# A change to a kernel

A Trainium2 kernel in Tile. Each change is traced through the code before it is run; then its result is given, and at the end why.

## The reference

~~~python
import jax, jax.numpy as jnp
from jax import lax
import numpy as np
D_MODEL = 1024
BATCH = 1
SEQ = 2048
DEPTH = 1
GRID_W = 64
HEAD_DIM = 64
A_HEADS = D_MODEL // (2 * HEAD_DIM)
A_KV_HEADS = A_HEADS // 4
A_WINDOW = 128
A_BLOCK = 128
B_HEADS = D_MODEL // (2 * HEAD_DIM)
B_KH_MAX = 8
B_KW = 16
D_FF = 4 * D_MODEL
EPS = 1e-6
A_WIDTH = A_HEADS * HEAD_DIM
A_KV_WIDTH = A_KV_HEADS * HEAD_DIM
B_WIDTH = B_HEADS * HEAD_DIM
IN_WIDTH = A_WIDTH + 2 * A_KV_WIDTH + 3 * B_WIDTH + 2 * D_MODEL
kernel_name = "hybrid_window_gqa_natten_gated_encoder"
def rms_norm(x, g):
    xf = x.astype(jnp.float32)
    var = jnp.mean(xf * xf, axis=-1, keepdims=True)
    return (xf * lax.rsqrt(var + EPS)).astype(x.dtype) * g
def alibi_slopes(n):
    return 2.0 ** (-8.0 * jnp.arange(1, n + 1, dtype=jnp.float32) / n)
def windowed_gqa(q, k, v, sink):
    b, s, _, d = q.shape
    nb = s // A_BLOCK
    grp = A_HEADS // A_KV_HEADS
    qb = q.reshape(b, nb, A_BLOCK, A_KV_HEADS, grp, d)
    pad = ((0, 0), (A_BLOCK, A_BLOCK), (0, 0), (0, 0))
    kp = jnp.pad(k, pad)
    vp = jnp.pad(v, pad)
    slopes = alibi_slopes(A_HEADS).reshape(A_KV_HEADS, grp)
    sink_f = sink.astype(jnp.float32).reshape(A_KV_HEADS, grp)
    scale = d ** -0.5
    def block(i):
        qi = qb[:, i]
        ki = lax.dynamic_slice_in_dim(kp, i * A_BLOCK, 3 * A_BLOCK, axis=1)
        vi = lax.dynamic_slice_in_dim(vp, i * A_BLOCK, 3 * A_BLOCK, axis=1)
        q_pos = i * A_BLOCK + jnp.arange(A_BLOCK)
        k_pos = (i - 1) * A_BLOCK + jnp.arange(3 * A_BLOCK)
        dist = jnp.abs(q_pos[:, None] - k_pos[None, :])
        valid = (dist <= A_WINDOW) & (k_pos[None, :] >= 0) & (k_pos[None, :] < s)
        sc = jnp.einsum('bqkgd,bskd->bkgqs', qi, ki).astype(jnp.float32) * scale
        sc = sc - slopes[:, :, None, None] * dist.astype(jnp.float32)
        sc = jnp.where(valid, sc, -jnp.inf)
        sink_col = jnp.broadcast_to(sink_f[None, :, :, None, None], sc.shape[:-1] + (1,))
        p = jax.nn.softmax(jnp.concatenate([sc, sink_col], axis=-1), axis=-1)[..., :-1]
        return jnp.einsum('bkgqs,bskd->bqkgd', p.astype(v.dtype), vi)
    out = lax.map(block, jnp.arange(nb))
    return jnp.moveaxis(out, 0, 1).reshape(b, s, A_WIDTH)
def neighborhood_attn(q, k, v, rpb):
    b, s, h, d = q.shape
    rows = s // GRID_W
    kh = min(B_KH_MAX, rows)
    qg = q.reshape(b, rows, GRID_W, h, d)
    kg = k.reshape(b, rows, GRID_W, h, d)
    vg = v.reshape(b, rows, GRID_W, h, d)
    cols = jnp.arange(GRID_W)
    col_start = jnp.clip(cols - B_KW // 2, 0, GRID_W - B_KW)
    col_idx = col_start[:, None] + jnp.arange(B_KW)[None, :]
    dc = col_idx - cols[:, None] + (B_KW - 1)
    rpb_f = rpb.astype(jnp.float32)
    scale = d ** -0.5
    def row(r):
        r0 = jnp.clip(r - kh // 2, 0, rows - kh)
        kr = lax.dynamic_slice_in_dim(kg, r0, kh, axis=1)
        vr = lax.dynamic_slice_in_dim(vg, r0, kh, axis=1)
        kn = kr[:, :, col_idx]
        vn = vr[:, :, col_idx]
        qr = lax.dynamic_index_in_dim(qg, r, axis=1, keepdims=False)
        sc = jnp.einsum('bchd,brckhd->bhcrk', qr, kn).astype(jnp.float32) * scale
        dr = r0 + jnp.arange(kh) - r + (B_KH_MAX - 1)
        bias = rpb_f[:, dr[:, None, None], dc[None, :, :]]
        sc = sc + jnp.transpose(bias, (0, 2, 1, 3))[None]
        p = jax.nn.softmax(sc.reshape(b, h, GRID_W, kh * B_KW), axis=-1)
        p = p.reshape(b, h, GRID_W, kh, B_KW).astype(v.dtype)
        return jnp.einsum('bhcrk,brckhd->bchd', p, vn)
    out = lax.map(row, jnp.arange(rows))
    return jnp.moveaxis(out, 0, 1).reshape(b, s, B_WIDTH)
def setup_inputs(seed: int = 0) -> dict:
    key = jax.random.key(seed)
    ks = jax.random.split(key, 14)
    f32 = jnp.float32
    def nrm(k, shape, scale):
        return jax.random.normal(k, shape, f32) * scale
    return {
        "x": nrm(ks[0], (BATCH, SEQ, D_MODEL), 1.0),
        "norm_mix": 1.0 + nrm(ks[1], (DEPTH, D_MODEL), 0.02),
        "w_in": nrm(ks[2], (DEPTH, D_MODEL, IN_WIDTH), D_MODEL ** -0.5),
        "b_gate": nrm(ks[3], (DEPTH, 2 * D_MODEL), 0.01),
        "sink": nrm(ks[4], (DEPTH, A_HEADS), 0.5),
        "rpb": nrm(ks[5], (DEPTH, B_HEADS, 2 * B_KH_MAX - 1, 2 * B_KW - 1), 0.1),
        "w_proj_a": nrm(ks[6], (DEPTH, A_WIDTH, D_MODEL), A_WIDTH ** -0.5),
        "w_proj_b": nrm(ks[7], (DEPTH, B_WIDTH, D_MODEL), B_WIDTH ** -0.5),
        "w_out": nrm(ks[8], (DEPTH, D_MODEL, D_MODEL), D_MODEL ** -0.5),
        "norm_mlp": 1.0 + nrm(ks[9], (DEPTH, D_MODEL), 0.02),
        "w_up": nrm(ks[10], (DEPTH, D_MODEL, D_FF), D_MODEL ** -0.5),
        "w_down": nrm(ks[11], (DEPTH, D_FF, D_MODEL), D_FF ** -0.5),
        "norm_final": 1.0 + nrm(ks[12], (D_MODEL,), 0.02),
    }
def reference(x, norm_mix, w_in, b_gate, sink, rpb, w_proj_a, w_proj_b, w_out,
              norm_mlp, w_up, w_down, norm_final):
    b, s, _ = x.shape
    sizes = [A_WIDTH, A_KV_WIDTH, A_KV_WIDTH, B_WIDTH, B_WIDTH, B_WIDTH, D_MODEL, D_MODEL]
    offsets = [int(o) for o in np.cumsum(sizes)[:-1]]
    for l in range(DEPTH):
        h = rms_norm(x, norm_mix[l])
        z = h @ w_in[l]
        q_a, k_a, v_a, q_b, k_b, v_b, g_a, g_b = jnp.split(z, offsets, axis=-1)
        y_a = windowed_gqa(q_a.reshape(b, s, A_HEADS, HEAD_DIM),
                           k_a.reshape(b, s, A_KV_HEADS, HEAD_DIM),
                           v_a.reshape(b, s, A_KV_HEADS, HEAD_DIM), sink[l])
        y_b = neighborhood_attn(q_b.reshape(b, s, B_HEADS, HEAD_DIM),
                                k_b.reshape(b, s, B_HEADS, HEAD_DIM),
                                v_b.reshape(b, s, B_HEADS, HEAD_DIM), rpb[l])
        gates = jax.nn.sigmoid((jnp.concatenate([g_a, g_b], axis=-1) + b_gate[l])
                               .astype(jnp.float32)).astype(x.dtype)
        merged = (gates[..., :D_MODEL] * (y_a @ w_proj_a[l])
                  + gates[..., D_MODEL:] * (y_b @ w_proj_b[l]))
        x = x + merged @ w_out[l]
        h2 = rms_norm(x, norm_mlp[l])
        x = x + jnp.square(jax.nn.relu(h2 @ w_up[l])) @ w_down[l]
    return rms_norm(x, norm_final)
_drawn_inputs = setup_inputs
def setup_inputs(seed=0):
    import zlib
    import numpy as np
    out = dict(_drawn_inputs(seed))
    spreads = {}
    factors = {'norm_mix': 8.0,
     'b_gate': 39.19,
     'sink': 8.0,
     'rpb': 6.998,
     'norm_mlp': 9.203,
     'norm_final': 8.252}
    for name, (base, spread) in spreads.items():
        noise = np.random.default_rng([zlib.crc32(name.encode()), seed]).standard_normal(out[name].shape)
        drawn = base * np.exp(spread * noise) if base else spread * noise
        out[name] = __import__('jax').numpy.asarray(drawn.astype(out[name].dtype))
    for name, factor in factors.items():
        out[name] = (out[name] * factor).astype(out[name].dtype)
    return out
~~~

## The kernel

This version passes the check below. Parts that the changes do not touch are left out, as marked.

~~~python
from contextlib import ExitStack, nullcontext
import concourse.bass as bass
import concourse.tile as tile
from concourse import mybir
from concourse.masks import make_identity
from concourse._compat import with_exitstack
F32 = mybir.dt.float32
F32R = mybir.dt.float32r
AF = mybir.ActivationFunctionType
ALU = mybir.AluOpType
PSUM = bass.MemoryType.PSUM
DRAM = bass.MemoryType.DRAM
D = 1024
S = 2048
HD = 64
AH = 8
BH = 8
FF = 4096
EPS = 1e-6
P = 128
KC = D // P
NB = 4
BT = 512
# ... lines 24 to 26 left out
O_QA, O_KA, O_VA, O_QB, O_KB, O_VB, O_GA, O_GB = 0, 512, 640, 768, 1280, 1792, 2304, 3328
# ... lines 28 to 74 left out
def encoder_layer(ctx, tc, x, norm_mix, w_in, b_gate, sink, rpb, w_pa, w_pb, w_out,
                  norm_mlp, w_up, w_down, norm_final, dist_a, mask_b, out):
    nc = tc.nc
    V, A, G, PE, SY = nc.vector, nc.scalar, nc.gpsimd, nc.tensor, nc.sync
    def pool(name, side=None, space=None, stack=None):
        kw = {"reuse_waits": "tile"} if space is not DRAM else {}
# ... lines 81 to 87 left out
    cp = pool("cp", side="left")
    cr = pool("cr", side="right")
# ... lines 90 to 96 left out
    def T(pl, shape, dt, tag, bufs):
        n_t[0] += 1
        pl = pl[tag] if isinstance(pl, dict) else pl
        return pl.tile(shape, dt, tag=tag, bufs=bufs, name=f"{tag}_{n_t[0]}")
# ... lines 101 to 103 left out
    bg = cp.tile([P, 24], F32, name="bg")
    sink_t = cp.tile([P, AH], F32, name="sink_t")
    power = cr.tile([P, 1], F32, name="power")
    G.memset(power, -0.5)
    warm = cp.tile([P, 1], F32, name="warm")
    G.memset(warm, 1.0)
# ... lines 110 to 116 left out
    ks_a = [dp.tile([2, P, S // 2], F32, name=f"ks_a{m}") for m in range(2)]
    vs_a = [dp.tile([2, P, 8, P], F32, name=f"vs_a{m}") for m in range(2)]
    qs_b = [dp.tile([2, P, 4, 4, P], F32, name=f"qs_b{t}") for t in range(4)]
    ks_b = [dp.tile([2, P, S], F32, name=f"ks_b{t}") for t in range(4)]
# ... lines 121 to 125 left out
    y_a = [dp.tile([256, S], F32, name=f"y_a{g}") for g in range(2)]
    y_b = [dp.tile([P, S], F32, name=f"y_b{t}") for t in range(4)]
    x2d = [dp.tile([BT, D], F32, name=f"x2d{b}") for b in range(NB)]
    tabs = [dp.tile([BH, T_ROWS * w], F32, name=f"tab{n}") for n, w in enumerate((24, 32, 24))]
# ... lines 130 to 135 left out
    def split_weights(raw, hl, eng):
        A.copy(hl[:, 0], raw)
        eng.tensor_tensor(out=hl[:, 1], in0=raw, in1=hl[:, 0].bitcast(F32), op=ALU.subtract)
    def slice_of(parts):
        return split_slice(load_slice(parts), V)
    def load_slice(parts):
        raw = T(wp, [P, KC, P], F32, "raw", 3)
        at = 0
        for ap, n in parts:
# ... lines 145 to 147 left out
    def split_slice(raw, eng=G):
        hl = T(wp, [P, 2, KC, P], F32R, "whl", 2)
        split_weights(raw, hl, eng)
        return hl
    def cols(w, c, n=P):
        return w[:, c : c + n]
    def mm3(ps, lh, ll, rh, rl, first, last):
        PE.matmul(ps, lh, rh, start=first, stop=False)
        PE.matmul(ps, lh, rl, start=False, stop=False)
        PE.matmul(ps, ll, rh, start=False, stop=last)
    def feature_tile(ps, hl, pages):
        hi, lo = pages
        for k in range(KC):
            mm3(ps, hl[:, 0, k, :], hl[:, 1, k, :], hi[k // 4][:, k % 4, :], lo[k // 4][:, k % 4, :],
                k == 0, k == KC - 1)
    last_dma = [None]
    def load_tile(pl, tag, bufs, rows):
# ... lines 165 to 171 stand in the diff
            half = t[:, n * 512 : (n + 1) * 512]
            if n and other is not None:
                V.tensor_tensor_reduce(out=other(), in0=half, in1=half, scale=1.0 / D if mean else 1.0, scalar=0.0,
                                       op0=ALU.mult, op1=ALU.add, accum_out=st[:, 1:2])
                continue
            A.activation(junk, half, AF.Square, scale=float(D) ** -0.5 if mean else 1.0, accum_out=st[:, n : n + 1])
# ... lines 178 to 185 stand in the diff
                A.activation(t, t, AF.Copy, scale=rstd_of(pl, t, jp, True, small, other))
# ... lines 187 to 195 stand in the diff
            last_dma[0] = SY.dma_start(dv[a][:, 8 * g : 8 * g + 8], h3[32 * a : 32 * a + 32]).ins
    def by_token(c):
        return c.rearrange("p (t a c) -> p t a c", t=4, a=4)
    def by_place(c):
        return c.rearrange("p (a t c) -> p t a c", t=4, a=4)
    def turned(ps, tiles, k):
        for t in range(4):
            PE.transpose(ps[:, t * P : (t + 1) * P], tiles[t][:, k * P : (k + 1) * P], ident)
    def add(eng, out, a, b, op=ALU.add):
        return eng.tensor_tensor(out=out, in0=a, in1=b, op=op).ins
    rounded = [None]
    def split(src, hi, lo, eng):
        rounded[0] = A.copy(hi, src).ins
        return eng.tensor_tensor(out=lo, in0=src, in1=hi.bitcast(F32), op=ALU.subtract).ins
    def mm3s(ps, lh, ll, rh, rl, first, last):
        PE.matmul(ps, lh, rh, start=first, stop=False, skip_group_check=True)
        PE.matmul(ps, lh, rl, start=False, stop=False, skip_group_check=True)
        PE.matmul(ps, ll, rh, start=False, stop=last, skip_group_check=True)
    def halves(t):
        return t[:, 0:2], t[:, 2:4]
    def ring(stack, tag, shape, dt, bufs, side="right"):
        pl = pool(f"r_{tag}", side=side, stack=stack)
        return lambda: T(pl, shape, dt, tag, bufs)
    PAGE = [P, 4, BT]
    xf = x[0]
    s_z = ExitStack()
    s_zp = ExitStack()
# ... lines 223 to 227 left out
    def zbank(pl, bufs=1):
        n_ps[0] += 1
        return pl.tile([P, 512], F32, tag="b", bufs=bufs, name=f"zb_{n_ps[0]}")
    s_h = ExitStack()
    in_page = {n: ring(s_h, f"zh{n}", PAGE, F32R, 2, "left") for n in (1, 2, 6, 3)}
    in_raw = ring(s_z, "zraw", PAGE, F32, 4, "left")
    s_x = ExitStack()
    xp = pools(s_x, "left", ("xin",), "x0")
    in_sum = ring(s_z, "zS", [P, 4, 256], F32, 2)
    in_v2 = ring(s_z, "zv2", [P, 1024], F32, 1)
    in_page[5] = ring(s_z, "zh5", PAGE, F32R, 2)
    in_c = ring(s_z, "zc", [P, BT], F32, 9)
    in_e = ring(s_z, "ze", [P, 2, BT], F32, 3)
    in_whl = ring(s_z, "zwhl", [P, 2, 4, 256], F32R, 3)
    s_kv = ExitStack()
    kvw = ring(s_kv, "kvw", [P, 4, 256], F32, 2)
    xp.update(pools(s_kv, "right", ("junk", "st"), "x0"))
# ... lines 245 to 249 left out
    def x_tiles(pl, b, bufs):
        out = []
        for t in range(4):
            xt = T(pl, [P, D], F32, "xin", bufs) if t < bufs else in_v2()
# ... lines 254 to 262 left out
    ORDER = (1, 2, 5, 6, 7, 4, 3)
    def in_weights(c, w):
        return [row_half(c, w, p) for p in range(2)]
    def left_parts(src, w, eng):
        hl = in_whl()[:, :, :, 0:w]
        last_part[0] = split(src, hl[:, 0], hl[:, 1], eng)
        return hl
    last_part = [None]
    def in_left(ws, w, skip=(), order=ORDER):
        a11, a21 = ws[0][:, :, 0:w], ws[0][:, :, w : 2 * w]
        a12, a22 = ws[1][:, :, 0:w], ws[1][:, :, w : 2 * w]
        def parts(src, eng):
            return left_parts(src, w, eng)
        s1, s2 = None, None
        for n in order:
            if n in skip:
                continue
            if n == 5:
                s1 = in_sum()[:, :, 0:w]
                add(V, s1, a21, a22)
            elif n == 6:
                add(V, a21, a11, a21, ALU.subtract)
                s2 = in_sum()[:, :, 0:w]
                add(V, s2, a22, a21, ALU.subtract)
            elif n == 3:
                add(V, a12, a12, s2, ALU.subtract)
            yield parts({1: a11, 2: a12, 5: s1, 6: s2, 7: a21, 4: a22, 3: a12}[n], V)
    def v_parts(col, b, vt, p2, v2):
# ... lines 291 to 303 left out
        hi, lo = (vv[(slice(None),) * z + (n,)] for n in range(2))
        A.copy(hi.bitcast(F32R), p2v)
        V.tensor_tensor(out=lo.bitcast(F32R), in0=p2v, in1=hi, op=ALU.subtract)
        return out
    def qk_parts(col, b, src, t2):
        th, tl = t2[:, 0], t2[:, 1]
        if O_QB <= col < O_VB:
            if col < O_KB:
                pv = src.rearrange("p (r j c) -> p j r c", r=8, j=4)
                hv, hr, lr = (flipped(t) for t in (th, th.bitcast(F32R), tl.bitcast(F32R)))
            else:
                pv = src.rearrange("p (q r x) -> p q r x", q=2, r=4)
                hv, hr, lr = (t.rearrange("p (q x r) -> p q r x", q=2, r=4)
                              for t in (th, th.bitcast(F32R), tl.bitcast(F32R)))
            A.copy(hr, pv)
            V.tensor_tensor(out=lr, in0=pv, in1=hv, op=ALU.subtract)
        else:
            scale = 1.0 if col == O_KA else 0.125
            A.activation(th.bitcast(F32R), src, AF.Copy, scale=scale)
            V.scalar_tensor_tensor(out=tl.bitcast(F32R), in0=src, scalar=scale, in1=th,
                                   op0=ALU.mult, op1=ALU.subtract)
        parts = [(e, t2[e * 64 : e * 64 + 64]) for e in range(2)]
        if col < O_KA:
            dst, h = qs_a[col // 256][b // 2], col // P % 2 * 2
            dst = dst.rearrange("(z p) h i q -> p z h (i q)", z=2)
            return [(dst[:, :, h + e, b % 2 * BT : (b % 2 + 1) * BT], t) for e, t in parts]
        if O_QB <= col < O_KB:
            dst = qs_b[(col - O_QB) // P]
            return [(dst[e].rearrange("(z p) b j q -> p z b (j q)", z=2)[:, :, b], t) for e, t in parts]
        dst, o = (ks_a[b // 2], b % 2 * BT) if col == O_KA else (ks_b[(col - O_KB) // P], b * BT)
        return [(dst[e].rearrange("(z p) t -> p z t", z=2)[:, :, o : o + BT], t) for e, t in parts]
# ... lines 335 to 354 left out
    def half_tanh(out, z, f):
        A.activation(out, z, AF.Tanh, scale=0.5, bias=bg[:, f : f + 1])
    def in_quad(c, w, lf, right, ybanks=ypool, zbanks=zpool):
# ... lines 358 to 360 left out
        for n in ORDER:
            hl, (rh, rl) = next(lf), right[n]
# ... lines 363 to 396 left out
    def in_seeded(c, w, lf, right, b0=0):
        x, y, z = [None] * 2, [None] * 2, [None] * 2
        u2, c22 = [None] * 2, [None] * 2
        for n in ORDER_3:
            hl, (rh, rl) = next(lf), right[n]
# ... lines 402 to 431 left out
    def scaled(out, ps, k):
        A.activation(out, ps, AF.Copy, scale=g_mix[:, k : k + 1])
    def scaled_less(out, ps, k, t):
        return V.scalar_tensor_tensor(out=out, in0=ps, scalar=g_mix[:, k : k + 1], in1=t, op0=ALU.mult,
                                      op1=ALU.subtract).ins
    gate_quads = [(O_GA + n * BT, 256) for n in range(4)]
    QUADS = [(O_KA, P), (O_QA, 256), (O_QB, 256), *gate_quads[:2], (O_KB, 256), (O_VB, 256), *gate_quads[2:]]
# ... lines 439 to 444 left out
    tiles = [x_tiles(xp, 0, 8), None]
    with nc.allow_non_contiguous_dma(reason="small per-feature vectors"):
# ... lines 447 to 451 left out
    tiles[1] = x_tiles(xp, 1, 8)
    ws1.append(row_half(*QUADS[1], 1))
    with tc.issue_after(last_dma[0]), nc.allow_non_contiguous_dma(reason="small per-feature vectors"):
        SY.dma_start(bg[:, 0:16], b_gate[0].rearrange("(k p) -> p k", p=P))
        SY.dma_start(sink_t, bcast(sink[0], AH))
    G.tensor_scalar(bg[:, 0:16], bg[:, 0:16], 0.5, 1.0, ALU.mult, ALU.mult)
    normalised(xp, tiles[0], other=in_c)
    right = {n: (in_page[n](), in_page[n]()) for n in (1, 2)}
# ... lines 460 to 471 left out
    normalised(xp, tiles[1], by_scalar=True, other=in_c)
# ... lines 473 to 490 left out
        right[n] = (in_page[n](), in_page[n]())
# ... lines 492 to 512 left out
        right[n] = (in_page[n](), in_page[n]())
# ... lines 514 to 543 left out
    def wo_parts(k, own):
        rows = [own(), own()]
# ... lines 546 to 550 left out
        def part(n, src):
            hi = in_c()
# ... lines 553 to 568 left out
    def own():
        return T(xp, [P, D], F32, "xin", 3)
    def h1_sums(k):
        lo, hi = own(), own()
# ... lines 573 to 613 left out
    for q in range(2, len(QUADS)):
# ... lines 615 to 629 left out
        if q == SECOND:
            right, b0 = right2, 2
# ... lines 632 to 636 left out
        lf = list(in_left(ws, QUADS[q][1], (1, 2) if q == 2 else (), ORDER if q == 2 else ORDER_3))
# ... lines 638 to 678 left out
    def load_ka(g, m, lo=0, hi=S // 2):
# ... lines 680 to 685 left out
    def attn_a(u, g, i):
        c0, c1 = (1 if i == 0 else 0), (2 if i == 15 else 3)
        lo, hi = c0 * P, c1 * P
# ... lines 689 to 709 left out
        A.activation(nm, mx, AF.Copy, scale=-1.0)
        V.tensor_tensor(out=es, in0=sink_t[:, 4 * g : 4 * g + 4], in1=mx, op=ALU.subtract)
# ... lines 712 to 714 left out
        V.tensor_tensor(out=sm, in0=sm, in1=es, op=ALU.add)
# ... lines 716 to 734 left out
        for c in range(c0, c1):
            pt = psum("pt", 2)
            for h in range(4):
                last = PE.transpose(pt[:, h * P : (h + 1) * P], s[:, h, c * P : (c + 1) * P], ident).ins
            marks.append(last)
            ph = T(ap_, [P, 512], F32R, "ph", 3)
            pl = T(ap_, [P, 512], F32R, "pl", 3)
# ... lines 742 to 757 left out
    def drive(units, live, last, ahead=2):
# ... lines 759 to 778 left out
    def in_chunks(ps, hl, pages):
        hi, lo = pages
# ... lines 781 to 802 left out
    def y_pages(b0):
        at, n = now[0], 0
        for b in (b0, b0 + 1):
            ypages[b] = [in_page[(6, 3, 1, 2)[b]]() for _ in range(2)]
            for g in range(2):
                h, l = (halves(t)[g] for t in ypages[b])
                SY.dma_start(l.bitcast(F32), y_a[g][:, b * BT : (b + 1) * BT].rearrange("(c p) t -> p c t", p=P))
                with tc.issue_after(casts[min(at + 3 + n + n // 2, len(casts) - 1)]):
                    A.copy(h, l.bitcast(F32))
                    V.tensor_tensor(out=l, in0=l.bitcast(F32), in1=h.bitcast(F32), op=ALU.subtract)
                n += 1
    casts, now, v_loads, q_loads = [], [0], [], []
    def load_z(f, b, i, tied=True):
        z = T(wp, [P, 2, BT], F32, "z", 4)
        u = now[0] // 4 + 2
        with tc.issue_after(v_loads[u]) if tied and u < len(v_loads) else nullcontext():
# ... lines 819 to 821 left out
    def proj_tiles(f):
# ... lines 823 to 827 left out
        for b in (0, 2):
            for i in range(2):
# ... lines 830 to 832 left out
                for j in range(2):
                    hi, lo = ypages[b + j]
                    ps = psum("mm", 1) if f + b < 8 else psum("s", 3)
                    for c in range(4):
                        cc = 4 * i + c
                        mm3(ps, hl[:, 0, cc, :], hl[:, 1, cc, :], hi[:, c], lo[:, c], c == 0, c == 3)
# ... lines 839 to 853 left out
    for n, g, m in ((4, 0, 0), (9, 0, 1), (14, 1, 1)):
        drive((attn_a(u, *units_a[u]) for u in range(at, n)), live, False)
        with tc.issue_after(began[n - 1]):
# ... lines 857 to 861 left out
    paced(fill, given, 84, 92, 12, last=True)
    del marks[:]
    flush(queue=SY)
    s_a.close()
    s_b = ExitStack()
    bp = pools(s_b, "right", ("masks", "kb0", "qb", "braw0", "stb", "biass0", "biass1", "biasl", "braw1", "kb1"), "b")
    bp.update(pools(s_b, "left", ("sb0", "sb1", "vb0", "vb1", "sb2", "vb2", "phb", "plb"), "b"))
    boff, bstart, btotal = bias_layout()
    n_raw, n_short = [0], [0]
    masks = T(bp, [P, btotal], mybir.dt.bfloat16, "masks", 1)
    with tc.issue_after(began[20]):
        SY.dma_start(masks, mask_b)
    jstart = {0: bstart[0], 1: bstart[2], 2: bstart[4]}
    def load_raw(h, jt):
        j = (0, 1, 3)[jt]
        w = B_W[j]
        raw = T(bp, [P, 512], F32, f"braw{(n_raw[0] + 1) % 2 if n_raw[0] > 1 else 0}", 1)[:, : 16 * w]
# ... lines 879 to 881 left out
        if n_raw[0] < 3:
            with tc.issue_after(began[20]):
                SY.dma_start(raw, src)
        else:
            G.dma_start(raw, src)
        return raw
    def make_bias_b(raw, jt):
# ... lines 889 to 891 left out
        t = T(bp, [P, 40 * w], F32, "biasl" if jt == 1 else f"biass{1 - n_short[0] % 2}", 1)
        for i in (0, 1, 3):
# ... lines 894 to 896 left out
            out, mask, rows = t[:, o : o + n], masks[:, jstart[jt] + o : jstart[jt] + o + n], raw[:, at : at + n]
            G.tensor_tensor(out=out.rearrange("p (q x r) -> p q x r", x=w, r=4),
                            in0=rows.rearrange("p (q r x) -> p q x r", x=w, r=4),
                            in1=mask.rearrange("p (q x r) -> p q x r", x=w, r=4), op=ALU.add)
        return t
    def load_k(h):
        k = T(bp, [P, 2, S], F32R, f"kb{h % 2}", 1)
        kd = ks_b[h // 2][h % 2]
        for to, src in ((k[:, 0], kd), (k[0:64, 1], kd[64:128]), (k[64:128, 1], kd[0:64])):
            behind_load = v_loads if h == 1 else q_loads
            with tc.issue_after(behind_load[-1]) if h else nullcontext():
                SY.dma_start(to.bitcast(F32), src)
            yield k
    def attn_b(n_u, h, j, k, bias):
# ... lines 911 to 913 left out
        q = T(bp, [P, 4, P], F32R, "qb", 3)
        q_loads.append(SY.dma_start(q.bitcast(F32), qs_b[t][e][:, :, j]).ins)
        yield
        v = T(bp, [P, 8, P], F32R, f"vb{n_u % 3}", 1)
        v_loads.append(SY.dma_start(v[: 4 * w].rearrange("p (b c) d -> p b (c d)", b=4).bitcast(F32),
                                    vs_b[t][4 * B_C0[j] : 4 * (B_C0[j] + w), :, e * 256 : e * 256 + 256]).ins)
        st = T(bp, [P, 4, 4], F32, "stb", 8)
# ... lines 921 to 923 left out
        for i in range(4):
# ... lines 925 to 931 left out
            si = T(bp, [P, 512], F32, f"sb{n_u % 3}", 4)
            V.tensor_tensor_reduce(out=si[:, :n], in0=ps[:, :n], in1=bias[:, o : o + n], scale=1.0, scalar=-3.0e38,
                                   op0=ALU.add, op1=ALU.max, accum_out=mx[:, i : i + 1])
            s.append(si)
        A.activation(nm, mx, AF.Copy, scale=-0.125)
        for i in range(4):
            n = B_NR[i] * w
            A.activation(s[i][:, :n], s[i][:, :n], AF.Exp, bias=nm[:, i : i + 1], scale=0.125,
                         accum_out=sm[:, i : i + 1])
        V.reciprocal(ri, sm)
        for i in range(4):
            n = B_NR[i] * w
            G.tensor_scalar(s[i][:, :n], s[i][:, :n], ri[:, i : i + 1], 0.5, ALU.mult, ALU.mult)
        yield
        po, first = [None], [True]
        def result(pair, kp, pieces, ph, pl):
# ... lines 948 to 950 left out
            for c, i0, ni, o in pieces:
                for z, src in enumerate((ph, pl)):
# ... lines 953 to 964 left out
        for pair in range(4):
            pt = psum("pt", 2)
            at, pieces = 0, []
            for c in (2 * pair, 2 * pair + 1):
                i0, ni = B_USE[c]
                for i in range(i0, i0 + ni):
                    rr = (4 * c - B_R0[i]) * w
                    last = PE.transpose(pt[:kp, at + (i - i0) * P : at + (i - i0 + 1) * P], s[i][:, rr : rr + kp], ident)
                pieces.append((c, i0, ni, at))
                at += ni * P
            marks.append(last.ins)
            ph = T(bp, [P, 512], F32R, "phb", 3)
            pl = T(bp, [P, 512], F32R, "plb", 3)
            casts.append(A.copy(ph[:kp, :at], pt[:kp, :at]).ins)
            V.tensor_tensor(out=pl[:kp, :at], in0=pt[:kp, :at], in1=ph[:kp, :at].bitcast(F32), op=ALU.subtract)
            if pair == 0:
                pieces.reverse()
            behind(lambda pair=pair, pieces=pieces, ph=ph, pl=pl: result(pair, kp, pieces, ph, pl))
    def all_b():
        order = [(h, j) for h in range(BH) for j in ((0, 3, 1, 2) if h == 0 else range(4))]
        tables = [(h, JT[j]) for h, j in order if j != 2]
# ... lines 986 to 988 left out
        for h in range(BH):
            k = k_next
            for n, j in enumerate((0, 3, 1, 2) if h == 0 else range(4)):
# ... lines 992 to 1002 left out
    def ahead_of(units, n):
# ... lines 1004 to 1008 left out
        yield from ready
    units = ahead_of(all_b(), 1)
    drive((next(units) for _ in range(15)), live, False)
# ... lines 1012 to 1016 left out
    s_b.close()
    s_y.close()
    s_pg = ExitStack()
    p4 = pools(s_pg, "right", ("yraw",), "m")
    ring_r = ring(s_pg, "pgr", [P, 2, 2, BT], F32R, 4)
    p4.update(pools(s_pg, "right", ("z",), "m"))
    ring_l, y_behind = [None], [None]
    def load_y(m):
        ys = {}
        for j in range(2):
            ys[j] = [ring_r() for _ in range(2)]
            for c in range(4):
                raw = T(p4, [P, BT], F32, "yraw", 4)
                with tc.issue_after(y_behind[0]) if y_behind[0] else nullcontext():
# ... lines 1031 to 1035 left out
                V.tensor_tensor(out=lc, in0=raw, in1=hc.bitcast(F32), op=ALU.subtract)
# ... lines 1037 to 1042 left out
    s_h.close()
    s_pp.close()
# ... lines 1045 to 1049 left out
    h2d = [dp.tile([D, BT], F32, name=f"h2d{b}") for b in range(NB)]
    s_wo = ExitStack()
    p4x = pools(s_wo, "left", ("junk", "ht", "xr"), "m")
    s_m = ExitStack()
    ring_l[0] = ring(s_m, "pgl", [P, 2, 2, BT], F32R, 6, "left")
    p4x.update(pools(s_m, "left", ("m0", "m1", "m2", "m3"), "m"))
    p4x["st"] = cp
    with nc.allow_non_contiguous_dma(reason="small per-feature vectors"):
        SY.dma_start(g_mix, norm_mlp[0].rearrange("(k p) -> p k", p=P))
    n_bank = [0]
    def bank():
        n_bank[0] += 1
        return bank_at((n_bank[0] - 1) % 8)
    ats = [None] + [[dp.tile([P, 2, BT], F32, name=f"at{n}_{k}") for k in range(16)] for n in range(1, 8)]
    s_up = ExitStack()
    up_page, up_rings = {}, {}
    def up_homes(*tags):
# ... lines 1067 to 1073 stand in the diff
                up_page[int(t[2])] = made[t]
        up_rings.update(made)
    n_whl = [0]
    def up_whl():
        n_whl[0] += 1
        return (up_rings["whla"] if n_whl[0] % 3 == 1 else up_rings["whlb"])()
    def up_weights(q, behind=None):
        ws = []
        for p in range(2):
            w = up_rings["raw"]()
            with tc.issue_after(behind) if behind else nullcontext():
                SY.dma_start(w, w_up[0][p * BT : (p + 1) * BT, q * BT : (q + 1) * BT].rearrange("(k p) f -> p k f", p=P))
# ... lines 1086 to 1092 left out
    def up_left_steps(ws, out, behind=None, eng=V):
        a11, a21 = ws[0][:, :, 0:256], ws[0][:, :, 256:512]
        a12, a22 = ws[1][:, :, 0:256], ws[1][:, :, 256:512]
        def parts(src, eng):
            hl = up_whl()
            split(src, hl[:, 0], hl[:, 1], eng)
            return hl
        with tc.issue_after(behind) if behind else nullcontext():
            out[1] = parts(a11, V)
        yield
        s1 = up_rings["S"]()
        with tc.issue_after(behind) if behind else nullcontext():
            add(V, s1, a21, a22)
        out[5] = parts(s1, V)
        yield
        add(eng, a21, a11, a21, ALU.subtract)
        s2 = up_rings["S"]()
# ... lines 1110 to 1124 stand in the diff
    def by_gain(t, k):
        A.activation(t, t, AF.Copy, scale=g_mix[:, k : k + 1])
# ... lines 1127 to 1133 stand in the diff
            if n == 1:
                by_gain(lo, k)
            A.copy(hi.bitcast(F32R), lo)
            V.tensor_tensor(out=lo.bitcast(F32R), in0=lo, in1=hi, op=ALU.subtract)
            for z, t in enumerate((hi, lo)):
# ... lines 1139 to 1146 stand in the diff
        t1, t3, t2, t4 = b[0, 0], b[0, 1], b[1, 1], b[1, 0]
        for n, out, x, y in ((5, t1, t3, t1), (7, t3, t2, t3), (6, t2, t2, t1), (4, t4, t4, t2)):
# ... lines 1149 to 1154 stand in the diff
        def block(b, j, p):
            with tc.issue_after(wo_dma[0]) if not m else nullcontext():
                SY.dma_start(b, h2d[2 * m + j][p * BT : (p + 1) * BT, :].rearrange("(k p) t -> p k t", p=P))
            if m:
                for k in range(4):
                    by_gain(b[:, k], 4 * p + k)
            return b
        def parts(n, src, p=None):
            hi, lo = up_page[n](), up_page[n]()
            if p is None:
                for s, h, l in zip(halves(src), halves(hi), halves(lo)):
                    last = split(s, h, l, V)
            else:
                for k in range(4):
                    scaled(hi[:, k], src[:, k], 4 * p + k)
                    last = scaled_less(lo[:, k], src[:, k], 4 * p + k, hi[:, k].bitcast(F32))
            right[n] = (hi, lo)
            page_done[0] = last
# ... lines 1173 to 1178 left out
        def made(n):
            b = up_rings["raw"]()
            SY.dma_start(b, h2s_d[n].rearrange("(k p) t -> p k t", p=P))
            return b
        def loaded(n):
            right[n] = up_page[n](), up_page[n]()
            for t, d in zip(right[n], h2p_d[n]):
                SY.dma_start(t.bitcast(F32), d.rearrange("(k p) t -> p k t", p=P))
        if m:
# ... lines 1188 to 1190 left out
            parts(6, made(6))
            yield right
            parts(2, block(up_rings["raw"](), 0, 1))
            parts(7, made(7))
            parts(4, made(4))
            parts(3, block(up_rings["rb"](), 1, 1))
            return
        b11 = block(up_rings["raw"](), 0, 0)
        yield
        b12 = block(up_rings["raw"](), 1, 0)
        t = up_rings["raw"]()
        for o, x, y in zip(*map(halves, (t, b12, b11))):
            add(V, o, x, y, ALU.subtract)
        parts(1, b11, 0)
        parts(5, t, 0)
        yield
        with tc.issue_after(last_left[0]):
            gained(t, 0)
        yield
        with tc.issue_after(last_left[0]):
            gained(b12, 0)
        yield
        b22 = block(up_rings["raw"](), 1, 1)
        gained_less(t, b22, 1, t)
        parts(6, t)
        yield right
        b21 = block(up_rings["rb"](), 0, 1)
        parts(2, b21, 1)
        yield right
        gained_less(b12, b22, 1, b12)
        parts(7, b12)
        gained_less(b21, b21, 1, t)
        parts(4, b21)
        yield
        with tc.issue_after(last_square[0]):
            parts(3, b22, 1)
    def squared(c, src=None):
        if src is None:
            A.activation(c, c, AF.Relu)
        else:
            A.activation(by_token(c), by_place(src), AF.Relu)
        last_square[0] = A.activation(c, c, AF.Square).ins
    last_square = [None]
    def last_page(rights):
# ... lines 1235 to 1241 stand in the diff
            return add(V, by_token(out), by_place(ps), by_token(c))
        def keep(n, a, c):
            stored[0] = SY.dma_start(ats[n][2 * q + a][:, m], c).ins
        for n in (1, 5, 6, 2, 7, 4, 3):
            hl, (rh, rl) = lf[n], right[n]
            last = None
            for a in range(2):
                if n == 1:
                    x[a] = bank()
                elif n == 5:
                    z[a] = bank()
                elif n == 6:
# ... lines 1254 to 1258 left out
                if n == 1:
                    c1[a] = up_rings["c"]()
                    A.copy(by_token(c1[a]), by_place(ps))
                elif n == 6:
                    u2[a] = up_rings["c"]()
                    last = plus(u2[a], ps, c1[a])
                elif n == 2:
                    c11[a] = up_rings["c"]()
                    squared(c11[a], ps)
                    keep(1, a, c11[a])
                elif n == 7:
                    c22[a] = up_rings["c"]()
                    plus(c22[a], ps, c1[a])
                    last = plus(c22[a], z[a], c22[a])
                    squared(c22[a])
                    keep(4, a, c22[a])
                elif n == 4:
                    last = plus(c1[a], ps, c1[a])
                    squared(c1[a])
                    keep(2, a, c1[a])
                elif n == 3:
                    a11, a12, a21, a22 = c11[a], c1[a], u2[a], c22[a]
                    last = plus(a21, ps, a21)
                    squared(a21)
                    s1, s2, s4 = up_rings["c"](), up_rings["c"](), up_rings["c"]()
                    add(V, s1, a21, a22)
                    keep(5, a, s1)
                    add(V, a21, a11, a21, ALU.subtract)
                    keep(7, a, a21)
                    add(V, s2, s1, a11, ALU.subtract)
# ... lines 1289 to 1297 stand in the diff
        rights, lf = up_right(0), {}
        next(rights)
        yield
        next(rights)
        ws = up_weights(0, wo_dma[0])
        yield
        rest = up_left_steps(ws, lf, eng=G)
        started.extend((rights, lf, rest))
        for _ in range(2):
            next(rest)
        yield
    ORDER_O = (1, 2, 5, 6, 3, 7, 4)
    wo_dma, z_behind, last_left = [None], [None], [None]
    def out_operands(ms):
# ... lines 1312 to 1315 left out
        def half(n, h, w):
            a11, a21 = (ms[h][:, :, j] for j in range(2))
            a12, a22 = (ms[2 + h][:, :, j] for j in range(2))
            t = ring_l[0]()
            src = {1: a11, 2: a12, 5: a21, 6: a21, 7: a11, 4: a22, 3: a12}[n]
            if n == 5:
                add(V, src, a21, a22)
            elif n in (6, 7, 3):
                add(V, src, *{6: (a21, a11), 7: (a22, a21), 3: (a12, a21)}[n], ALU.subtract)
# ... lines 1325 to 1331 left out
    def out_products(m, operands, rows, beside):
# ... lines 1333 to 1335 left out
        for n in ORDER_O:
# ... lines 1337 to 1340 left out
            for h in range(2):
                l, r = ready[h]
                for t in range(4):
# ... lines 1344 to 1351 left out
                        continue
                    i, j = {1: (0, 0), 2: (0, 0), 5: (1, 1), 6: (0, 1), 7: (1, 1), 4: (1, 0), 3: (0, 1)}[n]
                    xc = None if n == 1 else rows[i][t][:, j * BT : (j + 1) * BT]
                    if n == 1:
                        y[t] = bank_at(t)
                        A.copy(y[t], ps)
                    else:
                        add(V, xc, ps, xc)
                    if n in (4, 3):
                        i = int(n == 4)
                        put(x2d[2 * m + i][t * P : (t + 1) * P], rows[i][t])
# ... lines 1363 to 1369 stand in the diff
            if n < 2:
                with tc.issue_after(wo_dma[0]):
                    rows[1].extend(x_row(m, 1, 2 * n + t) for t in range(2))
            elif m == 0 and n in (3, 5):
                y_behind[0] = wo_dma[0]
                if n == 3:
                    z_behind[0] = wo_dma[0]
                state["y"] = next(loads)
            elif m == 1 and n:
                if n < 5:
# ... lines 1380 to 1395 stand in the diff
        ys = state["y"]
        ms = [T(p4x, [P, 2, 2, BT], F32, f"m{i}", 1) for i in range(4)]
        hls = {}
        operands = out_operands(ms)
        n_g = [0]
        old, rows = rows, [[], []]
        def gated(f):
            if f % 2 == 0:
                hls[f // 2] = slice_of([(cols(w_pb[0], (f + i) * P), 4) for i in range(2)])
            with tc.issue_after(z_behind[0]) if m and f < 4 else nullcontext():
                gated_at(f)
        def gated_at(f):
            hl, c0 = hls[f // 2], 4 * (f % 2)
            g, ga = T(wp, [P, 2, BT], F32, "z", 4), T(p4, [P, 2, BT], F32, "z", 2)
# ... lines 1410 to 1420 left out
            add(G, ms[f // 2][:, f % 2], ga, g)
        for f in range(8):
            if m:
                i = f // 4
                turned_out(h2d[i], T(p4x, [P, 2 * BT], F32, "ht", 1), old[i], f % 4)
            gated(f)
            if f == 3:
                with tc.issue_after(last_dma[0]):
                    ready = [next(operands), next(operands)]
            if f >= 4:
                with tc.issue_after(last_dma[0]):
                    rows[0].append(x_row(m, 0, f % 4))
        if m == 1:
            s_pg.close()
            s_w.close()
        def all_operands():
            yield from ready
            yield from operands
        beside = beside_out(m)
        out_products(m, all_operands(), rows, beside)
# ... lines 1441 to 1459 stand in the diff
            lf = up_left(up_weights(0))
        next(rights, None)
        ws = None
        for q in range(8):
            lf = up_left(ws, page_done[0] if m == 0 and q == 1 else None) if q else lf
# ... lines 1465 to 1477 stand in the diff
    da = ring(s_dn, "da", [P, 2, BT], F32, 4)
    dwh = ring(s_dn, "dwh", [P, 2, BT], F32R, 4)
    dah = ring(s_dn, "dah", [P, 2, 2, BT], F32R, 4)
    dt = ring(s_dn, "dt", [P, BT], F32, 2)
    t2_ = ring(s_dn, "t2", [P, BT], F32, 16)
    x2_ = ring(s_dn, "x2", [P, BT], F32, 8)
    p5_ = ring(s_dn, "p5", [P, BT], F32, 8)
    junk_ = ring(s_dn, "junk", [P, BT], F32, 2)
    st_ = ring(s_dn, "st", [P, 4], F32, 16)
    gf = ring(s_dn, "gf", [P, D], F32, 1)()
    rows = [ring(s_dn, tag, [P, BT], F32, 8) for tag in "XYZW"]
    X, Y, Z, W = ([r() for _ in range(8)] for r in rows)
    SY.dma_start(gf, bcast(norm_final, D))
    G.tensor_scalar(gf, gf, float(D) ** 0.5, 1.0, ALU.mult, ALU.mult)
    def left(n, k, part=None):
        raw, hl = da(), dah()
        use = slice(0, 2) if part is None else slice(part, part + 1)
# ... lines 1495 to 1503 left out
    def make_t2(k):
        b11, b12, b22 = w_block(k, 0, 0), w_block(k, 0, 1), w_block(k, 1, 1)
        t2[k] = t2_()
        add(V, b12, b22, b12, ALU.subtract)
        add(V, t2[k], b12, b11)
    def right_raw(n, k):
# ... lines 1510 to 1515 left out
        add(V, t, *((t2[k], w) if n == 7 else (w, t2[k])), ALU.subtract)
# ... lines 1517 to 1523 left out
    def add_x2(c, i, j, t):
        r = row_of(i, t)
        xt = x2_()
        SY.dma_start(xt, x2d[r // BT][r % BT : r % BT + P, j * BT : (j + 1) * BT])
# ... lines 1528 to 1533 left out
        A.activation(junk, c, AF.Square, accum_out=sums[i, t][:, j : j + 1])
    def finish(c, i, t):
        st = sums[i, t]
        r = st[:, 2 : 3]
        V.scalar_tensor_tensor(out=r, in0=st[:, 0:1], scalar=D * EPS, in1=st[:, 1:2], op0=ALU.add, op1=ALU.add)
        G.tensor_tensor(out=r, in0=r, in1=power, op=ALU.pow)
        o = out[0, row_of(i, t) : row_of(i, t) + P]
        late, early = 1 - i, i
        V.scalar_tensor_tensor(out=c[late], in0=c[late], scalar=r, in1=gf[:, late * BT : (late + 1) * BT],
                               op0=ALU.mult, op1=ALU.mult)
        A.activation(c[early], c[early], AF.Copy, scale=r)
# ... lines 1545 to 1578 left out
    for n in (1, 6, 2, 7, 5, 3, 4):
        for group in ((range(8),) if n != 4 else (range(4), range(4, 8))):
            part = None if n != 4 else group[0] // 4
            end = 14 if n == 4 and part == 1 else 16
            banks = {t: bank() for t in group}
            def products(t, k):
                at = slice((t % 4) * P, (t % 4 + 1) * P)
                mm3s(banks[t], lf[:, 0, t // 4, at], lf[:, 1, t // 4, at], rt[:, 0], rt[:, 1], k == 0, k == 15)
            last = []
            for k in range(16):
                lf, rt = left(n, k, part), right_(n, k)
# ... lines 1590 to 1593 left out
                if k >= end:
                    last.append((k, lf, rt))
# ... lines 1596 to 1602 left out
            for t in group:
                for k, lf, rt in last:
                    products(t, k)
                if last:
                    evict(n, t, banks[t])
            if not last:
# ... lines 1609 to 1613 left out
def kernel(**inputs):
# ... lines 1615 to 1617 left out
    from concourse import mybir as _mybir
    from concourse.bass_utils import run_bass_kernel_spmd as _run
# ... lines 1620 to 1626 left out
    for i, (shape, dtype) in enumerate(_OUTS):
# ... lines 1628 to 1634 left out
~~~

## The check

Each version is built for the chip and then run in the instruction-level simulator with its race detector on. The run must end, and the outputs must be finite and agree with the reference within bounds. A version can fail by a data race, a semaphore race, a deadlock, NaN or inf, wrong values, a read of memory that it has not written, or a refusal by the build. The simulator fills memory that was never written with NaN and refuses most reads of bytes that still belong to an earlier tile. Tile gives a tile its slot at its first write; tiles of one tag take their slots in the order in which the code first writes them, while other ready work may be reordered; a deadlock over slots is found when the kernel is built. The race detector takes semaphore waits and drains, with what follows from them, as order. Queue order serves between TensorE's matmuls and transposes, except in the row-tile case below; on another engine it does not order a compute instruction's write after an earlier compute instruction's read, whatever the distance. It also counts as data races, when nothing orders them, two engines on one PSUM bank and 32-partition quadrant, reads included; two matmuls from different row tiles of one tiling mode into one bank and quadrant; and two Pool instructions in which different Q7 cores both read or both write the same 16 partitions, the cores being counted from each operand's start partition. A wait on an engine's compute instruction covers its earlier compute instructions. Most reads of SBUF or PSUM bytes last written under another tensor's name are refused, padding included.

## Change 1, to the kernel above

~~~diff
--- before.py
+++ after.py
@@ -165,7 +165,7 @@
         t = T(pl, [P, D], F32, tag, bufs)
         last_dma[0] = SY.dma_start(t, rows).ins
         return t
-    def rstd_of(pl, t, jp=None, mean=False, small=False, other=None):
+    def rstd_of(pl, t, jp=None, mean=False, small=False, other=None, into=None):
         st = T(pl, [P, 4], F32, "st", 4)
         junk = T(pl if jp is None else jp, [P, 512], mybir.dt.bfloat16 if small else F32, "junk", 1)
         for n in range(2):
@@ -178,8 +178,9 @@
         r = st[:, 2 : 3]
         V.scalar_tensor_tensor(out=r, in0=st[:, 0:1], scalar=EPS if mean else D * EPS, in1=st[:, 1:2],
                                op0=ALU.add, op1=ALU.add)
-        G.tensor_tensor(out=r, in0=r, in1=power, op=ALU.pow)
-        return r
+        into = r if into is None else into
+        G.tensor_tensor(out=into, in0=r, in1=power, op=ALU.pow)
+        return into
     def normalised(pl, tiles, jp=None, by_scalar=False, small=False, other=None):
         for t in tiles:
             if by_scalar:
@@ -187,9 +188,11 @@
             else:
                 V.tensor_scalar(t, t, rstd_of(pl, t, jp, other=other), float(D) ** 0.5, ALU.mult, ALU.mult)
     def turned_out(d, ht, tiles, g):
+        turned_parts(d, ht, [t[:, g * 256 : (g + 1) * 256] for t in tiles], g)
+    def turned_parts(d, ht, parts, g):
         hv = ht.rearrange("p (j t c) -> p t j c", j=8, t=4)
         for t in range(4):
-            V.transpose(out=hv[:, t], in_=tiles[t][:, g * 256 : (g + 1) * 256].rearrange("p (j c) -> p j c", j=8))
+            V.transpose(out=hv[:, t], in_=parts[t].rearrange("p (j c) -> p j c", j=8))
         h3 = ht.rearrange("p (j x) -> p j x", j=8)
         dv = d.rearrange("(j i) (a x) -> a i j x", i=32, a=4)
         for a in range(4):
@@ -1067,7 +1070,7 @@
         made = {}
         for t in tags:
             shape, dt, bufs = {"raw": (PAGE, F32, 5), "whla": ([P, 2, 4, 256], F32R, 1), "whlb": ([P, 2, 4, 256], F32R, 2),
-                               "S": ([P, 4, 256], F32, 2), "rb": (PAGE, F32, 1), "chunk": ([P, BT], F32, 4),
+                               "S": ([P, 4, 256], F32, 2), "rb": (PAGE, F32, 1), "chunk": ([P, 2, BT], F32, 2),
                                "c": ([P, BT], F32, 11)}.get(t, (PAGE, F32R, 2))
             made[t] = ring(s_up, f"u{t}", shape, dt, bufs)
             if t[:2] == "bh":
@@ -1110,15 +1113,15 @@
         add(eng, s2, a22, a21, ALU.subtract)
         out[6] = parts(s2, eng)
         yield
-        out[2] = parts(a12, eng)
-        yield
-        out[7] = parts(a21, eng)
-        yield
-        out[4] = parts(a22, eng)
+        out[2] = parts(a12, V)
+        yield
+        out[7] = parts(a21, V)
+        yield
+        out[4] = parts(a22, V)
         last_left[0] = rounded[0]
         yield
-        add(eng, a12, a12, s2, ALU.subtract)
-        out[3] = parts(a12, eng)
+        add(V, a12, a12, s2, ALU.subtract)
+        out[3] = parts(a12, V)
     h2s_d = {n: dp.tile([BT, BT], F32, name=f"h2sum{n}") for n in (5, 6, 7, 4)}
     h2p_d = {n: [dp.tile([BT, BT], F32, name=f"h2part{n}{z}") for z in range(2)] for n in (1, 5)}
     stored = [None]
@@ -1127,7 +1130,8 @@
     def parts_ahead(n):
         src = h2d[2] if n == 1 else h2s_d[n]
         for k in range(4):
-            lo, hi = up_rings["chunk"](), up_rings["chunk"]()
+            t = up_rings["chunk"]()
+            lo, hi = t[:, 0], t[:, 1]
             with tc.issue_after(stored[0]) if k == 0 and stored[0] else nullcontext():
                 SY.dma_start(lo, src[k * P : (k + 1) * P, :])
             yield
@@ -1139,8 +1143,10 @@
                 SY.dma_start(h2p_d[n][z][k * P : (k + 1) * P, :], t)
     def ahead(k):
         b = {}
+        for p in range(2):
+            t = up_rings["chunk"]()
+            b.update({(p, j): t[:, j] for j in range(2)})
         for j, p in ((0, 0), (1, 0), (1, 1), (0, 1)):
-            b[p, j] = up_rings["chunk"]()
             with tc.issue_after(stored[0]):
                 SY.dma_start(b[p, j], h2d[2 + j][p * BT + k * P : p * BT + (k + 1) * P, :])
             by_gain(b[p, j], 4 * p + k)
@@ -1149,6 +1155,27 @@
             yield
             add(V, out, x, y, ALU.subtract)
             SY.dma_start(h2s_d[n][k * P : (k + 1) * P, :], out)
+    def turns():
+        def rows_part(b, g):
+            t = up_rings["chunk"]().rearrange("p a c -> p (a c)").rearrange("p (t c) -> p t c", t=4)
+            with tc.issue_after(stored[0]):
+                SY.dma_start(t, x2d[2 + b].rearrange("(t p) c -> p t c", p=P)[:, :, g * 256 : (g + 1) * 256])
+            return t
+        own = up_rings["rb"]().rearrange("p (a k) c -> p a (k c)", a=2)
+        order = [(b, g) for g in (0, 2, 1, 3) for b in range(2)]
+        part = rows_part(*order[0])
+        yield
+        for n, (b, g) in enumerate(order):
+            for t in range(4):
+                A.activation(part[:, t], part[:, t], AF.Copy, scale=late_rstd(b, t))
+            yield
+            turned_parts(h2d[2 + b], own[:, n % 2], [part[:, t] for t in range(4)], g)
+            if n < 7:
+                part = rows_part(*order[n + 1])
+            yield
+    def late_rstd(b, t):
+        n = 16 + 4 * b + t
+        return bg[:, n : n + 1]
     page_done = [None]
     def up_right(m):
         right = {}
@@ -1235,7 +1262,7 @@
         for _ in range(2):
             yield
         next(rights, None)
-    def up_quad(m, q, lf, right, spread):
+    def up_quad(m, q, lf, right, spread, each):
         x, y, z = [None] * 2, [None] * 2, [None] * 2
         c1, u2, c11, c22 = [None] * 2, [None] * 2, [None] * 2, [None] * 2
         def plus(out, ps, c):
@@ -1289,9 +1316,9 @@
                     keep(6, a, s2)
                     add(V, s4, a12, s2, ALU.subtract)
                     keep(3, a, s4)
-            if last:
-                with tc.issue_after(last):
-                    next(spread, None)
+                if last and (a or each):
+                    with tc.issue_after(last):
+                        next(spread, None)
     started = []
     def up_start():
         up_homes("raw", "whla", "whlb", "bh1", "bh5", "S")
@@ -1363,7 +1390,12 @@
                         flush(1)
             if n in (4, 3):
                 flush()
-                normalised(p4x, rows[int(n == 4)], p4x, by_scalar=True, small=True)
+                i = int(n == 4)
+                if m == 0:
+                    normalised(p4x, rows[i], p4x, by_scalar=True, small=True)
+                else:
+                    for t in range(4):
+                        rstd_of(p4x, rows[i][t], p4x, True, True, into=late_rstd(i, t))
     def beside_out(m):
         loads = load_y(1) if m == 0 else up_start()
         for n in range(7):
@@ -1380,16 +1412,10 @@
                     next(loads)
                 else:
                     next(started[0])
-                if n == 6:
-                    free = T(p4x, [P, 2, 2, BT], F32, "m1", 1).rearrange("p a b c -> p a (b c)")
-                    turned_last(0, lambda g: free[:, g] if g < 2 else T(p4x, [P, 2 * BT], F32, "ht", 1), (0, 1, 2))
             yield
     def x_row(m, i, t):
         row0 = (2 * m + i) * BT + t * P
         return load_tile(p4x, "xr", 8, xf[row0 : row0 + P])
-    def turned_last(i, own, gs=range(4)):
-        for g in gs:
-            turned_out(h2d[2 + i], own(g), rows[i], g)
     state = {"y": next_y}
     rows = None
     for m in range(2):
@@ -1441,19 +1467,20 @@
     for _ in beside:
         pass
     s_m.close()
-    up_homes("bh6", "c", "bh2", "rb")
-    s_hu = ExitStack()
-    hu = ring(s_hu, "hu", [P, 2 * BT], F32, 4, "left")
+    s_wo.close()
+    up_homes("bh6", "c", "bh2", "rb", "bh7", "bh4", "chunk", "bh3")
     rights, lf, rest = started
     for _ in range(2):
         right = next(rights)
     for _ in rest:
         pass
-    turned_last(0, lambda t: hu(), (3,))
-    turned_last(1, lambda t: hu())
-    s_hu.close()
-    s_wo.close()
-    up_homes("bh3", "bh4", "chunk", "bh7")
+    def kept_ahead():
+        yield from turns()
+        yield from parts_ahead(1)
+        for k in range(4):
+            yield from ahead(k)
+        yield from parts_ahead(5)
+    kept = kept_ahead()
     for m in range(2):
         if m:
             right = next(rights)
@@ -1465,13 +1492,11 @@
             if m == 0 and q == 6:
                 rights = up_right(1)
                 next(rights)
-            spread = last_page(rights) if m == 0 and q == 0 else iter(())
-            if m == 0 and 1 <= q < 7:
-                spread = ahead(q - 2) if 2 <= q < 6 else parts_ahead(1 if q == 1 else 5)
+            spread = (kept if q else last_page(rights)) if m == 0 else iter(())
             next(spread, None)
             if q < 7:
                 ws = up_weights(q + 1, last_dma[0] if m == 0 and q == 0 else None)
-            up_quad(m, q, lf, right, spread)
+            up_quad(m, q, lf, right, spread, q > 0)
     s_up.close()
     s_dn = ctx.enter_context(ExitStack())
     dw = ring(s_dn, "dw", [P, BT], F32, 8)
~~~

### Trace

1. The hunks in order.
 - `rstd_of` gains `into`, a destination for the Pool `pow`.
 - `turned_out` delegates to the new `turned_parts`, which takes four [P,256] views.
 - Tag `chunk` goes from [P,BT] × 4 to [P,2,BT] × 2.
 - `up_left_steps` moves the parts of 2, 7, 4, 3 and one subtraction from `eng` to `V`.
 - `parts_ahead` and `ahead` take halves of chunk tiles.
 - New `turns` uses `rb`, `chunk`, `x2d[2..3]` and `h2d[2..3]`. New `late_rstd` uses `bg` columns 16..23.
 - `up_quad` gains `each` and advances `spread` inside the `a` loop.
 - `out_products` for m=1 keeps only the rstd. `turned_last` and its `m1`, `ht` and `hu` users go.
 - `s_wo` closes earlier and the remaining homes open in one call.
 - One generator `kept` spans the quads of m=0.

2. The `into` path: `G.tensor_tensor(out=into, in0=r, in1=power, op=ALU.pow)` has three [P,1] F32 SBUF operands, which Pool may access. Call `rstd_of(p4x, rows[i][t], p4x, True, True, into=...)` binds jp=p4x, mean=True, small=True, exactly what `normalised(..., by_scalar=True, small=True)` passed. The `st` tile is released after the pow. With `into=None` the result is still `r`.

3. Columns of `bg`: `n = 16 + 4 * b + t` gives 16..19 for b=0 and 20..23 for b=1, within `[P, 24]`. Printed uses elsewhere are `bg[:, 0:16]` (load and halving) and `bg[:, f : f + 1]`, the gate biases. Could `g_mix` be a view of columns 16:24? If so, the rstd would destroy the gain. Its definition is left out; no printed line puts it there, so this stays an unseen risk and cannot carry a verdict. Every new column is written at n==3 (i=0) or n==4 (i=1) of the m=1 products, before `turns` reads it.

4. Is the row complete at that time? `ORDER_O` is 1,2,5,6,3,7,4. Row half i=0 gets j=0 at n=2 and j=1 at 6 and 3. Row half i=1 gets j=1 at 5 and 7 and j=0 at 4. The `put` into `x2d[2 * m + i]` and the rstd follow at 3 and 4. `turns` reads `x2d[2 + b]`, which is 2*1+i with b=i, and scales by `late_rstd(b, t)`. It reads the unnormalised row back, so the product equals the old in-place scaling.

5. Shapes in `rows_part`: chunk [P,2,512] flattens to 1024 and splits into t=4, c=256. The source `"(t p) c -> p t c"` sliced at g*256 gives [128,4,256]; both last dims are contiguous. `own` is `rb` [P,4,512] viewed as [P,2,1024]. `turned_parts` views [P,1024] as j=8, t=4, c=32 and each part as j=8, c=32. Element order is the old one. The order list gives each b the groups 0, 2, 1, 3, so all 16 column blocks of 64-row groups in both `h2d` tensors are stored.

6. Hazards in `turns`. Trip 0: part 0 loaded, yield, four ACT scalings in place, yield, transposes into own[:,0], four stores, part 1 into the second chunk slot. Trip 2 rewrites own[:,0] and must follow the stores of trip 0; trip 2's load takes the slot of part 0, whose last reader is trip 0's transposes. Both are tile dependencies for which semaphores are generated. Trip 7 (b=1, g=3) uses own[:,1] and loads nothing more. No unfenced pair appears.

7. The single `rb` slot. In `up_right(0)`, `b21 = block(up_rings["rb"](), 0, 1)` is first written before the quads, and its last use is `parts(4, b21)`, reached by the `next(rights, None)` before q=0. `own` is taken at q=1. The m=1 `rb` block comes in the last part of `up_right(1)`. First writes follow code order with earlier users finished in code.

8. Chunk slots in `ahead`: two tiles are created up front; the first writes are `(0,0)` to tile 0 and then, for j=0,p=1, `b[1,0]` to tile 1. That matches creation order. Keys `b[p,j]` are as before, so t1, t3, t2, t4 name the same blocks. The next trip's load waits for the stores of this trip, which stand earlier on SY. `parts_ahead` holds one tile per k, so two suffice. No cycle is visible, and `stored[0]` is an earlier SY DMA whose edge binds only its engine.

9. Does `kept` finish before its DRAM results are read? Yields: `turns` 1+8×2=17, `parts_ahead(1)` 4, four `ahead` at 4 each 16, `parts_ahead(5)` 4; total 41, so 42 calls exhaust it. Quads with `each` true give one call at the top plus n in 6, 7, 4, 3 for two values of `a`, hence 9. q=1..5 gives 45. `up_right(1)` starts at q==6, after the 42nd call, so `h2p_d[1]`, `h2s_d` and `h2p_d[5]` are all written in code before being loaded. Order inside also holds: all `h2d` stores precede the reads in `parts_ahead(1)` and `ahead`.

10. `up_quad` at q=0 has `each` false: the call occurs only for a=1, four calls as before. `last_page` yields twice, then takes `parts(3, b22, 1)`; `issue_after(last_square[0])` sees an existing ACT instruction because n=2 has squared. With a=0, `last` is a V instruction already traced, so the edge runs forward.

11. Pools. Before and after, the up homes hold 7 pages × 16 KiB, raw 40, whl 24, S 8, c 22, rb 8 and chunk 8 KiB; chunk is 4×2 against 2×4. The total is unchanged and no left-side ring now stands beside it. Closing `s_m` then `s_wo` is in nesting order. Readers of `xr` rows (`put` and Square among them) stand in code before the close; nothing uses `rows` afterwards. The removed transposes from `xr` were the only late readers.

12. Left parts on V: `split` rounds with ACT, then V subtracts F32 operands into F32R, the form used for n=1 and 5. `a21` and `s2`, written by Pool, are read by V across engines with generated waits. `last_left[0] = rounded[0]` remains an ACT instruction. `last_dma[0]` at q==0 now names an earlier SY DMA, a harmless order edge.

13. The new ACT scalings take `bg[:, n:n+1]`, a [P,1] F32 operand, legal for ScalarE. No PSUM bank is touched.

14. Weighing: the riskiest new access is the read back of h2d-derived data for m=1, closed by 42 calls against the 45 of q=1..5. The reuse of `rb` is closed by the order in step 7. The remaining doubt is the unseen home of `g_mix`. The forecast is that the check is passed.

Verdict before the run: it passes the check (chance of passing: 79 in 100).

### Result

The version passed the check. It also gave the right result on a Trainium2 chip.

## Why change 1 passed

A near version produced NaN or inf:

~~~text
NonfiniteError: h2part50_11641 has 262144 nan elements, 100%
~~~

From that version to this one:

~~~diff
--- before.py
+++ after.py
@@ -1263,5 +1263,5 @@
             yield
         next(rights, None)
-    def up_quad(m, q, lf, right, spread):
+    def up_quad(m, q, lf, right, spread, each):
         x, y, z = [None] * 2, [None] * 2, [None] * 2
         c1, u2, c11, c22 = [None] * 2, [None] * 2, [None] * 2, [None] * 2
@@ -1317,7 +1317,7 @@
                     add(V, s4, a12, s2, ALU.subtract)
                     keep(3, a, s4)
-            if last:
-                with tc.issue_after(last):
-                    next(spread, None)
+                if last and (a or each):
+                    with tc.issue_after(last):
+                        next(spread, None)
     started = []
     def up_start():
@@ -1497,5 +1497,5 @@
             if q < 7:
                 ws = up_weights(q + 1, last_dma[0] if m == 0 and q == 0 else None)
-            up_quad(m, q, lf, right, spread)
+            up_quad(m, q, lf, right, spread, q > 0)
     s_up.close()
     s_dn = ctx.enter_context(ExitStack())
~~~

The change puts all preparation for m=1 into one generator, `kept`, which must finish before `up_right(1)`, created at `q == 6`, loads its results for m=1. Its yields are 17 in `turns`, 4 in `parts_ahead(1)`, 4 × 4 in `ahead` and 4 in `parts_ahead(5)`. That makes 41, so the 42nd `next` issues the last stores.

`if last and (a or each):`, now inside the `a` loop, and the argument `q > 0` keep this right. `last` is set for n = 6, 7, 4 and 3, each for two values of `a`, which gives eight calls, and `next(spread, None)` at the top adds one. Nine calls over q = 1..5 make 45, three more than needed.

The near version advanced once per n, so five calls a quad and 25 before q = 6. `parts_ahead(5)` is entered only on call 38, and even q = 1..7 would give 35. Nothing ever wrote `h2p_d[5]`. The message fits: `h2part50` is n=5, z=0, and 262144 = 512 × 512, 100% NaN. The `loaded` helper reads such tensors; its call for n=5 is likely in left-out lines.

The deciding rule is from the check's text and the message: memory never written holds NaN. Tile orders a read after writes already traced; it cannot supply a write that the code emits later or never.

The trace in hindsight. The forecast was right. Step 9 decided it: 41 yields, 42 calls, 45 available, which recounts correctly and closes exactly what broke the near version.

Step 5 is false in "all 16 column blocks of 64-row groups": `order` has eight entries, four 256-column groups for each of two `b`.

Step 8 is false in "then, for j=0,p=1, `b[1,0]` to tile 1": the loop runs (j,p) = (0,0), (1,0), (1,1), (0,1), so the second write is `b[0,1]` in tile 0 and the first write to tile 1 is `b[1,1]`. The slot order still holds.

Step 3 left the home of `g_mix` open, as its definition is left out; the right values speak against a clash with `bg` columns 16 to 23.

To carry over. When work that fills DRAM tensors is moved into a generator advanced from inside a loop, count its yields plus one against the `next` calls made before the first code that reads those tensors.
